# A change to a kernel

A Trainium2 kernel in Tile. Each change is traced through the code before it is run; then its result is given, and at the end why.

## The inputs

From the reference program:

~~~python
D_MODEL = 1024
BATCH = 1
SEQ = 512
DEPTH = 1
DEC_BATCH = 8
DEC_SEQ = 8
PAST_LEN = 4096
PAGE_SIZE = 128
CHUNK = 128
GM_WIDTH = D_MODEL
GM_GROUPS = 8
GM_GROUP_DIM = GM_WIDTH // GM_GROUPS
RET_HEADS = 8
RET_DK = D_MODEL // RET_HEADS
RET_DV = 2 * RET_DK
RET_QK = RET_HEADS * RET_DK
RET_V = RET_HEADS * RET_DV
D_FF = 2816
N_MOD = 9
EPS = 1e-6
ROPE_BASE = 10000.0
IN_SIZES = (GM_WIDTH, GM_WIDTH, RET_QK, RET_QK, RET_V, RET_V, D_MODEL, D_MODEL)
IN_COLS = sum(IN_SIZES)
SPLIT_POINTS = tuple(int(s) for s in np.cumsum(IN_SIZES)[:-1])
kernel_name = "hybrid_gmlp_retention_macaron_adaln_step"
_drawn_inputs = setup_inputs
def setup_inputs(seed: int = 0) -> dict:
    key = jax.random.key(seed)
    ks = jax.random.split(key, 32)
    f32 = jnp.float32
    def nrm(k, shape, scale):
        return jax.random.normal(k, shape, f32) * scale
    def gain(k, shape):
        return 1.0 + 0.02 * jax.random.normal(k, shape, f32)
    return {
        "x_prompt": nrm(ks[0], (BATCH, SEQ, D_MODEL), 1.0),
        "x_sample": nrm(ks[1], (DEC_BATCH, DEC_SEQ, D_MODEL), 1.0),
        "state_ret": nrm(ks[2], (DEPTH, DEC_BATCH, RET_HEADS, RET_DK, RET_DV), 0.5),
        "c_prompt": nrm(ks[3], (BATCH, D_MODEL), 1.0),
        "c_sample": nrm(ks[4], (DEC_BATCH, D_MODEL), 1.0),
        "w_ada": nrm(ks[5], (DEPTH, D_MODEL, N_MOD * D_MODEL), 0.5 * D_MODEL ** -0.5),
        "b_ada": nrm(ks[6], (DEPTH, N_MOD * D_MODEL), 0.01),
        "n1_g": gain(ks[7], (DEPTH, D_MODEL)),
        "w1_gate": nrm(ks[8], (DEPTH, D_MODEL, D_FF), D_MODEL ** -0.5),
        "w1_up": nrm(ks[9], (DEPTH, D_MODEL, D_FF), D_MODEL ** -0.5),
        "w1_down": nrm(ks[10], (DEPTH, D_FF, D_MODEL), D_FF ** -0.5),
        "nm_g": gain(ks[11], (DEPTH, D_MODEL)),
        "w_in": nrm(ks[12], (DEPTH, D_MODEL, IN_COLS), D_MODEL ** -0.5),
        "gm_ln_g": gain(ks[13], (DEPTH, GM_WIDTH)),
        "gm_ln_b": nrm(ks[14], (DEPTH, GM_WIDTH), 0.01),
        "gm_ws": nrm(ks[15], (DEPTH, GM_GROUPS, CHUNK, CHUNK), CHUNK ** -0.5),
        "gm_bs": gain(ks[16], (DEPTH, GM_GROUPS, CHUNK)),
        "w_a": nrm(ks[17], (DEPTH, GM_WIDTH, D_MODEL), GM_WIDTH ** -0.5),
        "w_b": nrm(ks[18], (DEPTH, RET_V, D_MODEL), RET_V ** -0.5),
        "w_o": nrm(ks[19], (DEPTH, D_MODEL, D_MODEL), D_MODEL ** -0.5),
        "n2_g": gain(ks[20], (DEPTH, D_MODEL)),
        "w2_gate": nrm(ks[21], (DEPTH, D_MODEL, D_FF), D_MODEL ** -0.5),
        "w2_up": nrm(ks[22], (DEPTH, D_MODEL, D_FF), D_MODEL ** -0.5),
        "w2_down": nrm(ks[23], (DEPTH, D_FF, D_MODEL), D_FF ** -0.5),
        "final_g": gain(ks[24], (D_MODEL,)),
    }
def setup_inputs(seed=0):
    import zlib
    import numpy as np
    out = dict(_drawn_inputs(seed))
    spreads = {}
    factors = {'n1_g': 8.0,
     'gm_ln_g': 20.668,
     'gm_ln_b': 43.274,
     'gm_bs': 172.276,
     'n2_g': 23.904,
     'final_g': 23.395,
     'w_b': 3.228}
    for name, (base, spread) in spreads.items():
        noise = np.random.default_rng([zlib.crc32(name.encode()), seed]).standard_normal(out[name].shape)
        drawn = base * np.exp(spread * noise) if base else spread * noise
        out[name] = __import__('jax').numpy.asarray(drawn.astype(out[name].dtype))
    for name, factor in factors.items():
        out[name] = (out[name] * factor).astype(out[name].dtype)
    return out
~~~

## The kernel

This version passes the check below. Parts that the changes do not touch are left out, as marked.

~~~python
from contextlib import ExitStack
import concourse.bass as bass
import concourse.tile as tile
from concourse import bass_utils, mybir
from concourse.masks import make_identity
from concourse._compat import with_exitstack
F32 = mybir.dt.float32
F32R = mybir.dt.float32r
AF = mybir.ActivationFunctionType
ALU = mybir.AluOpType
PSUM = bass.MemoryType.PSUM
DRAM = bass.MemoryType.DRAM
P = 128
D = 1024
KC = D // P
# ... lines 16 to 32 left out
GROUPS = (5, 6, 5, 6)
INTO = 28
MID = 45
HALF = (slice(0, H), slice(H, T))
PART = (slice(0, 320), slice(320, T))
PW = (320, T - 320)
BEGIN = """
xt0 xt1 xc0 xt2 xc1 xt3 xc2 xt4 xc3 s5 xt5 xc4 r5 r50 r51 r52 xt6 dg xc5 xt7 xc6 rw xS xc7
rr xr0 xr3 mm0 xr2 M0 tr0 xr1 mm1 m0 nh0 s0 M1 nl0 b00 tr1 b01 m1 wh0 tx0 b10 s1 b11 wl0
N11h0 N11h1 N11l0 N1h0 N11l1 mm2 tx1 N1l0 N1h1 h0a0 T2a1 M2 N1l1 nh1 T2a0 wh1 nl1 tr2 sn0
h1a0 m2 wl1 b20 b21 s2 B21h2 T2b0 B22h2 h0a1 B21l2 T2h0 N3c0 N4c0 N3h0 T2l0 N4h0 N3l0 mm3
B22l2 sn1 N4l0 M3 tr3 h1a1 m3 b30 s3 b31 B21h3 N3c1 p2ah B21l3 T2b1 h0b1 B22h3 p2al p2bh
T2h1 N3h1 N4c1 B22l3 N4h1 p2S h0b0 T2l1 p2U p2bl p2Sh N3l1 h1b0 p2V N4l1 p2Sl e0s0 e0s1 e0m0
e0m1 h1b1 e1a0 p2Uh e1t0 e1s0 p2Ul e1m0 Gh0 P1 e1a1 e1t1 e1s1 Gl0 P2 e1m1 P1s Gh1 Gl1 P5 P6
P5s P6s
"""
INTO_MIX = """
D00 D01 rs00 Wh2 sp00 sq00 ad00 Wl2 D10 rs01 px0 Wh3 sq01 ad01 Wl3 D11 sp01 rs10 sp10 sq10
ad10 Wh6 D20 rs11 Wl6 px1 sq11 sp11 ad11 D21 Wh4 rs20 sq20 Wl4 sp20 ad20 D30 rs21 Wh5 px2
sq21 Wl5 sp21 ad21 D40 rs30 sq30 sp30 ad30 Wh7 Wl7 D50 rs40 sq40 sp40 nh0 ad40 D60 rs50
sq50 nl0 sp50 ad50 wh0 D70 rs60 sq60 sp60 wl0 ad60 D31 rs70 sq70 nh1 sp70 ad70 nl1 D41 rs31
px3 sq31 sp31 rd0 wh1 D51 ad31 rq0 rs41 px4 q00 sq41 wl1 q10 sp41 ad41 q20 D61 rs51 px5 x00 sq51
sp51 ad51 D71 x10 b000 b010 x20 b100 x30 b110 N11h0 rs71 N11h1 rs61 px7 b210 N11l0 px6
sq71 N11l1 sq61 sp61 sp71 b300 ad61 h0a0 b310 b200 ad71 B21h3 B21h2 B21l3 B21l2 rd1 sn0 h0a1
rq1 q01 q11 q21 x01 h0b0 x11 b01 b00 s0 b11 s1 b10 tx0 sn1 tx1 N1h0 x21 h0b1 N1h1 N1l0 N1l1
b20 x31 b21 T2a1 b31 b30 h1a0 s3 e0s1 s2 B22h3 N3c1 B22h2 T2b1 N3h1 B22l2 p2bh T2h1 B22l3
h1a1 p2ah p2bl T2l1 e0s0 e0m0 p2al e0m1 N3l1 h1b0 p2S N4c1 p2U N4h1 T2a0 p2Sh P1 e1t0 T2b0
e1m0 p2Sl T2h0 h1b1 e1a0 T2l0 e1s0 P1s p2V N3c0 p2Uh P2 N4c0 N3h0 p2Ul N4h0 P5 e1a1 N3l0
N4l0 P6 P5s e1s1 N4l1 e1t1 P6s
e1m1
"""
INTO_FFN2 = """
W00 W01 Wh2 rs00 sq00 ad00 Wl2 W10 Wh3 rs01 px0 Wl3 sq01 ad01 W11 Wh4 rs10 sq10 Wl4 ad10 W20
Wh5 rs11 px1 Wl5 sq11 ad11 W21 Wh6 rs20 sq20 Wl6 ad20 W30 Wh7 rs21 px2 sq21 Wl7 ad21 W31
rs30 nh0 sq30 nl0 ad30 W40 rs31 wh0 px3 sq31 wl0 ad31 W50 rs40 nh1 sq40 nl1 ad40 W60 rs50
wh1 sq50 wl1 ad50 W70 rs60 sq60 ad60 W41 rs70 sq70 ad70 rd0 rs41 W51 rq0 px4 q00 sq41 q10
ad41 q20 x10 x00 b100 W61 b110 rs51 b010 x20 px5 N11h1 x30 sq51 b000 N11l1 ad51 b300 N11h0
W71 rs61 b310 N11l0 px6 b200 B21h3 sq61 B21l3 b210 ad61 B21h2 h0a1 rs71 B21l2 px7 sq71 ad71
rd1 sn1 h0a0 rq1 p2bh q01 q11 p2bl q21 x01 h0b1 sn0 x11 b00 s0 b01 b10 s1 b11 tx0 tx1 N1h0
# ... lines 72 to 78 stand in the diff
    nc = tc.nc
    PE, DVE, ACT, POOL = nc.tensor, nc.vector, nc.scalar, nc.gpsimd
    cst = ctx.enter_context(tc.tile_pool(name="cst", bufs=1))
    tp = ctx.enter_context(tc.tile_pool(name="tp", bufs=1))
    pp = ctx.enter_context(tc.tile_pool(name="pp", bufs=8, space=PSUM))
    dr = ctx.enter_context(tc.tile_pool(name="dr", bufs=1, space=DRAM))
    wp = ctx.enter_context(tc.tile_pool(name="wp", bufs=1))
    places = ExitStack()
    def lines(home, shape, **kw):
        n = 1
        for d in shape[1:]:
            n *= d
        t = home.tile([shape[0], -(-n // 16) * 16], F32, **kw)[:, 0:n]
        if len(shape) == 3:
            t = t.rearrange("p (a b) -> p a b", b=shape[2])
        if len(shape) == 4:
            t = t.rearrange("p (a b c) -> p a b c", b=shape[2], c=shape[3])
        return t
    count = [0]
    def nm(s):
        count[0] += 1
        return f"{s}_{count[0]}"
    now = {"wraw": None, "slu": None}
    turn = [0, 0]
    def pool(stack, name, side="left"):
        return stack.enter_context(tc.tile_pool(name=nm(name), bufs=1, side=side, reuse_waits="tile"))
    pool(ctx, "line", "right").tile([P, 24], F32, name="line")
    now["xa"], now["xs1"] = pool(places, "xa"), pool(places, "xs1")
    now["sn"], now["whs"] = pool(places, "sn"), pool(places, "whs")
    def slot(shape, dt=F32):
        turn[1] += 1
        if now["slu"] and turn[1] % (NSLOT + NSLOT2) < NSLOT2:
            return now["slu"].tile(shape, dt, tag="c", name=nm("c"), bufs=NSLOT2)
        return now["sl"].tile(shape, dt, tag="c", name=nm("c"), bufs=now["slots"])
    def nine(home, shape, dt=F32R):
        return now[home].tile(shape, dt, tag="x", name=nm(home), bufs=4 if home == "xa" else 3)
    def nine_w(shape):
        room = 9 * 256 - shape[1] * shape[2] * shape[3]
        return set_in(now["xs1"], shape, room, MID, tag="x", name=nm("xw"), bufs=3)
# ... lines 118 to 120 left out
        return pp.tile([P, 512], F32, tag="ps", name=nm("ps"), bufs=8)
    def set_in(home, shape, room=INTO, at=INTO, **kw):
# ... lines 123 to 125 left out
        t = home.tile([P, n + room], F32R, **kw)[:, at:at + n]
# ... lines 127 to 129 left out
    def raw4(shape):
        turn[0] += 1
        own = now["wraw"] is not None and turn[0] % 4 == 0
        return (now["wraw"] if own else wp).tile(
            [P] + shape, F32, tag="wraw", name=nm("wraw"), bufs=1 if own else 3
        )
    def whl(shape, at=INTO):
        small = len(shape) == 3 and shape[1] == 1
        tag = "whs" if small else "whl"
        return set_in(
            now["whs"] if small else wp, [P] + shape, 64, at + 32 if small else at,
            tag=tag, name=nm(tag), bufs=1 if small else 4,
        )
    def load_raw(src, k0, kc, c0, cols):
        raw = raw4([kc, cols])
        nc.sync.dma_start(
            out=raw, in_=src[k0 * P:(k0 + kc) * P, c0:c0 + cols].rearrange("(k p) c -> p k c", p=P)
        )
        return raw
    def high_low(shape, at=INTO):
        t = whl([2] + shape, at)
        return t[:, 0], t[:, 1]
    def split_w(raw, eng=None, at=INTO):
        hi, lo = high_low(list(raw.shape[1:]), at)
        ACT.copy(out=hi, in_=raw)
        now["lo"] = (eng or DVE).tensor_tensor(out=lo, in0=raw, in1=hi.bitcast(F32), op=ALU.subtract)
        return hi, lo
    def load_w(src, k0, kc, c0, cols, eng=None, at=INTO):
        return split_w(load_raw(src, k0, kc, c0, cols), eng, at)
    def split(hi, lo, src):
        ACT.copy(out=hi, in_=src)
        DVE.tensor_tensor(out=lo, in0=src, in1=hi.bitcast(F32), op=ALU.subtract)
    def run(order, steps):
        traced = nc.cur_bb.bb.instructions
        first = traced[-1]
        for s in order.split():
            steps.pop(s)()
        assert not steps, steps
        at = next(k for k in reversed(range(len(traced))) if traced[k] is first)
# ... lines 169 to 178 left out
    def in_order(insts):
        for p, q in zip(insts, insts[1:]):
            tc.add_manual_dep(
                q.ins, p.ins.name,
                mybir.DependencyInfo(mybir.DependencyClass.NoSync, mybir.DependencyReason.DATA),
                reason="order on one engine",
            )
# ... lines 186 to 209 left out
    xs = [xall[:, c] for c in range(KC)]
    def x2(p):
        return xall[:, 2 * p:2 * p + 2]
    now["hl"] = pool(hreg, "hl", "right")
    now["wraw"] = adas = pool(ffn1, "raw")
# ... lines 215 to 217 left out
    now["ada"], now["M"] = ada_tile, lambda: ada_tile()[:, 0]
# ... lines 219 to 225 left out
    POOL.memset(with_ones, 1.0)
    POOL.tensor_copy(out=onesr, in_=with_ones)
    epsT = lines(cst, [P, 1], name="epsT")
    POOL.memset(epsT, EPS)
# ... lines 230 to 232 left out
    POOL.memset(cs, 0.0)
    xtok = {}
    ss = lines(cst, [P, 2, NT], name="ss")
    POOL.memset(ss, 1.0)
# ... lines 237 to 247 left out
    DVE.tensor_copy(out=cs[:, :, 0:9], in_=psc[:, 0:72].rearrange("p (k c) -> p k c", c=9))
# ... lines 249 to 253 left out
    def ada_copy(ps):
        M = now["M"]()
# ... lines 256 to 268 left out
        DVE.tensor_tensor(out=dst, in0=t if len(dst.shape) == 3 else t.rearrange("p (m j) c -> p m j c", m=2),
                          in1=bias, op=ALU.add)
# ... lines 271 to 274 left out
    def ada_strip(s, pause=0.0):
        ps = bank()
        for kk in range(2):
            ws = [now["ada"]() for _ in range(2)]
# ... lines 279 to 333 left out
    def scaled(idx, f):
        t = lines(cst, [P, KC, 9], tag="gate", name=nm("gate"), bufs=1)
        DVE.tensor_scalar(out=t, in0=mT[:, idx * 8:(idx + 1) * 8, :], scalar1=f, scalar2=None, op0=ALU.mult)
        return t
    def bl(ap):
# ... lines 339 to 341 left out
    class Norm:
        def __init__(self, eng=POOL):
            self.eng, self.all = eng, None
# ... lines 345 to 347 left out
                self.all = tp.tile([P, T], F32, tag="all", name=nm("all"), bufs=1)
# ... lines 349 to 353 left out
        def sum(self, h):
            t = self.t[h].pop(0)
            if self.n[h]:
                (DVE if self.n[h] == KC - 1 else self.eng).tensor_tensor(
# ... lines 358 to 381 left out
    def resid(x, ps, c, h, g):
# ... lines 383 to 387 left out
        if h == 1:
            u = tp.tile([P, NS], F32, tag="s", name=nm("s"), bufs=3)
            DVE.tensor_tensor(out=bl(u), in0=bl(ps[:, w:PW[h]]), in1=bc(g[:, c, 1:9]), op=ALU.mult)
            return lambda: POOL.tensor_tensor(out=x[:, NP:T], in0=x[:, NP:T], in1=u, op=ALU.add)
# ... lines 392 to 396 left out
        ps = bank() if ps is None else ps
# ... lines 398 to 427 left out
    class Operands:
# ... lines 429 to 462 left out
        def lo(self, name, j):
            (hi, lo), src = (t[:, 2 * j:2 * j + 2] for t in op(name)), self.src(name, j)
            if name == "N11":
                DVE.scalar_tensor_tensor(
                    out=lo, in0=src, scalar=-1.0, in1=hi.bitcast(F32), op0=ALU.mult, op1=ALU.subtract
                )
            else:
                DVE.tensor_tensor(out=lo, in0=src, in1=hi.bitcast(F32), op=ALU.subtract)
        def tx(self, j):
# ... lines 472 to 474 left out
            else:
                self.t[j] = now["hl"].tile([P, 2, H], F32, tag="g", name=nm("tx"), bufs=2)
            DVE.tensor_tensor(out=self.t[j], in0=b11, in1=b12, op=ALU.subtract)
        def sums(self, name, j):
            b11, b12, b21, b22 = self.blocks(j)
            out, x, y, o = {
                "T2a": (b11, b11, b12, ALU.subtract), "T2b": (b11, b11, b22, ALU.add),
                "N3c": (b12, b12, b22, ALU.subtract), "N4c": (b21, b21, b11, ALU.subtract),
            }[name]
            DVE.tensor_tensor(out=out, in0=x, in1=y, op=o)
    def operand_steps(O):
        st = {}
        for j in range(2):
            for n in ("T2", "N3", "N4", "N1"):
                st[f"{n}h{j}"] = lambda n=n, j=j: O.hi(n, j)
                st[f"{n}l{j}"] = lambda n=n, j=j: O.lo(n, j)
            for n in ("B21", "B22"):
                st[f"{n}h{j + 2}"] = lambda n=n, j=j: O.hi(n, j)
                st[f"{n}l{j + 2}"] = lambda n=n, j=j: O.lo(n, j)
            st[f"N11h{j}"] = lambda j=j: O.hi("N11", j)
            st[f"N11l{j}"] = lambda j=j: O.lo("N11", j)
# ... lines 496 to 513 left out
    def pair_steps(p, greg):
        st = {}
        def G(i, f):
            if now.get("slf") is not greg:
                greg.close()
                now["sl"], now["slots"], now["slf"] = pool(greg, "slf", "right"), FSLOT, greg
            f(i)
        for i in range(2):
            for n, f in (("nh", "nh"), ("nl", "nl"), ("wh", "wh"), ("wl", "wl"), ("h0a", "h0a"), ("sn", "snaps"),
                         ("h1a", "h1a"), ("h0b", "h0b"), ("h1b", "h1b"), ("e0s", "e0s"), ("e0m", "e0m"),
                         ("e1a", "e1a"), ("e1s", "e1s"), ("e1t", "e1t"), ("e1m", "e1m")):
                st[f"{n}{i}"] = lambda i=i, f=f: getattr(p[i], f)()
            st[f"Gh{i}"] = lambda i=i: G(i, lambda i: p[i].finish_hi())
            st[f"Gl{i}"] = lambda i=i: G(i, lambda i: p[i].finish_lo())
        for n in ("p2ah", "p2al", "p2bh", "p2bl", "p2S", "p2Sh", "p2Sl", "p2U", "p2V", "p2Uh", "p2Ul"):
            st[n] = lambda n=n: getattr(p[2], n[2:])()
        for n, f in (("P1", "p1"), ("P2", "p2"), ("P5", "p5"), ("P6", "p6"), ("P1s", "p1s"), ("P5s", "p5s"), ("P6s", "p6s")):
            st[n] = lambda f=f: getattr(p[2], f)()
        return st
    def prod(ps, w, x, fresh):
        (wh, wl), (xh, xl) = w, x
        for j in range(4):
            for z, (s, m) in enumerate(((wh, xh), (wh, xl), (wl, xh))):
                PE.matmul(
                    ps[:, :H], lhsT=s[:, j * P:(j + 1) * P], rhs=m[:, j, :],
                    start=fresh and j == 0 and z == 0, stop=j == 3 and z == 2, skip_group_check=True,
                )
        tick(cost(4))
    def snap(ps, t=None):
        if t is None:
            t = now["sn"].tile([P, H], F32, tag="sn", name=nm("sn"), bufs=3)
        ACT.copy(out=t, in_=ps[:, :H])
        return t
    class Weights:
        def put_hi(self, names, src, neg=False):
            hl = whl([2, len(names), 512])
            if neg:
                ACT.activation(out=hl[:, 0], in_=src, func=AF.Copy, scale=-1.0)
            else:
                ACT.copy(out=hl[:, 0], in_=src)
            self.hl[names] = hl, src, neg
        def put_lo(self, names):
            hl, src, neg = self.hl[names]
            if neg:
                now["lo"] = DVE.scalar_tensor_tensor(
                    out=hl[:, 1], in0=src, scalar=-1.0, in1=hl[:, 0].bitcast(F32), op0=ALU.mult, op1=ALU.subtract
                )
            else:
                now["lo"] = DVE.tensor_tensor(out=hl[:, 1], in0=src, in1=hl[:, 0].bitcast(F32), op=ALU.subtract)
            for i, m in enumerate(names):
                self.w[m] = (hl[:, 0, i], hl[:, 1, i])
        def block_of(self, dst, i, z):
            src, c0 = self.cols[i]
            nc.sync.dma_start(
                out=dst, in_=src[z * 4 * P:(z + 1) * 4 * P, c0:c0 + P].rearrange("(k p) c -> p k c", p=P)
            )
        def finish_hi(self):
            self.G = slot([P, T], F32R), slot([P, T], F32R)
            ACT.copy(out=self.G[0], in_=self.g)
        def finish_lo(self):
            DVE.tensor_tensor(out=self.G[1], in0=self.g, in1=self.G[0].bitcast(F32), op=ALU.subtract)
        def gated(self):
            return now["hl"].tile([P, T], F32, tag="g", name=nm("g"), bufs=2)
    class Plain(Weights):
        def __init__(self, cols, n):
            self.cols, self.n, self.g, self.w, self.hl, self.raw = cols, n, None, {}, {}, []
            for z in range(2):
                t = raw4([2, 4, P])
                for i in range(2):
                    self.block_of(t[:, i], i, z)
                self.raw.append(t.rearrange("p m k c -> p m (k c)"))
        def nh(self):
            self.put_hi(("n11", "n21"), self.raw[0], True)
        def nl(self):
            self.put_lo(("n11", "n21"))
        def wh(self):
            self.put_hi(("a12", "a22"), self.raw[1])
        def wl(self):
            self.put_lo(("a12", "a22"))
        def h0a(self):
            self.A = [bank() for _ in range(2)]
            for ps, w in zip(self.A, ("n11", "n21")):
                prod(ps, self.w[w], op("N11"), True)
        def snaps(self):
            self.s = [snap(ps, half() if self.n and i else None) for i, ps in enumerate(self.A)]
        def h1a(self):
            self.D = [bank() for _ in range(2)]
            for ps, w in zip(self.D, ("n11", "n21")):
                prod(ps, self.w[w], op("N1"), True)
        def h0b(self):
            for ps, w in zip(self.A, ("a12", "a22")):
                prod(ps, self.w[w], op("B21"), False)
        def h1b(self):
            for ps, w in zip(self.D, ("a12", "a22")):
                prod(ps, self.w[w], op("B22"), False)
        def e0s(self):
            self.g = self.g or self.gated()
            ACT.activation(out=self.g[:, HALF[0]], in_=self.A[0][:, :H], func=AF.Silu)
        def e0m(self):
            g = self.g[:, HALF[0]]
            DVE.tensor_tensor(out=g, in0=self.A[1][:, :H], in1=g, op=ALU.mult)
        def e1a(self):
            self.g = self.g or self.gated()
            DVE.tensor_tensor(out=self.g[:, HALF[1]], in0=self.D[0][:, :H], in1=self.s[0], op=ALU.add)
        def e1s(self):
            ACT.activation(out=self.g[:, HALF[1]], in_=self.g[:, HALF[1]], func=AF.Silu)
        def e1t(self):
            self.t = half()
            DVE.tensor_tensor(out=self.t, in0=self.D[1][:, :H], in1=self.s[1], op=ALU.add)
        def e1m(self):
            g = self.g[:, HALF[1]]
            DVE.tensor_tensor(out=g, in0=g, in1=self.t, op=ALU.mult)
    class Pair(Weights):
        def __init__(self, cols):
            self.cols, self.w, self.hl = cols, {}, {}
            self.p, self.q = (raw4([2, 4, P]) for _ in range(2))
            for t, m, i, z in ((self.p, 0, 0, 0), (self.q, 1, 1, 0), (self.p, 1, 1, 1), (self.q, 0, 0, 1)):
                self.block_of(t[:, m], i, z)
            self.p, self.q = (t.rearrange("p m k c -> p m (k c)") for t in (self.p, self.q))
        def ah(self):
            self.put_hi(("a11", "a22"), self.p)
        def al(self):
            self.put_lo(("a11", "a22"))
        def bh(self):
            self.put_hi(("a12",), self.q[:, 0:1])
        def bl(self):
            self.put_lo(("a12",))
        def S(self):
            DVE.tensor_tensor(out=self.p[:, 1], in0=self.q[:, 1], in1=self.p[:, 1], op=ALU.add)
            DVE.tensor_tensor(out=self.q[:, 1], in0=self.q[:, 1], in1=self.p[:, 0], op=ALU.add)
        def U(self):
            DVE.tensor_tensor(out=self.p[:, 0], in0=self.p[:, 1], in1=self.p[:, 0], op=ALU.add)
        def Sh(self):
            self.put_hi(("s2", "s1"), self.p)
        def Sl(self):
            self.put_lo(("s2", "s1"))
        def V(self):
            DVE.tensor_tensor(out=self.q[:, 0], in0=self.p[:, 0], in1=self.q[:, 0], op=ALU.add)
        def Uh(self):
            self.put_hi(("s4", "s3"), self.q)
        def Ul(self):
            self.put_lo(("s4", "s3"))
        def splits(self):
            for f in (self.ah, self.al, self.bh, self.bl, self.S, self.U, self.Sh, self.Sl, self.V, self.Uh, self.Ul):
                f()
        def p1(self):
            self.A = bank()
            prod(self.A, self.w["a11"], op("N11"), True)
        def p1s(self):
            self.s1 = snap(self.A)
        def p2(self):
            self.C = bank()
            prod(self.C, self.w["a12"], op("B21"), True)
        def e2(self):
            self.g = self.gated()
            g = self.g[:, HALF[0]]
            DVE.tensor_tensor(out=g, in0=self.C[:, :H], in1=self.s1, op=ALU.subtract)
            ACT.activation(out=g, in_=g, func=AF.Silu)
        def p5(self):
            self.D = bank()
            prod(self.D, self.w["s1"], op("N1"), True)
        def p5s(self):
            self.s5 = snap(self.D)
        def p6(self):
            prod(self.A, self.w["s2"], op("T2"), False)
        def p6s(self):
            self.s2 = snap(self.A)
        def p3(self):
            prod(self.D, self.w["s4"], op("B22"), False)
            g = self.g[:, HALF[1]]
            DVE.tensor_tensor(out=g, in0=self.D[:, :H], in1=self.s2, op=ALU.subtract)
            ACT.activation(out=g, in_=g, func=AF.Silu)
        def p7(self):
            prod(self.A, self.w["s3"], op("N3"), False)
            self.t = half()
            DVE.tensor_tensor(out=self.t, in0=self.A[:, :H], in1=self.s5, op=ALU.subtract)
        def e7(self):
            g = self.g[:, HALF[1]]
            DVE.tensor_tensor(out=g, in0=g, in1=self.t, op=ALU.mult)
        def p4(self):
            prod(self.A, self.w["a22"], op("N4"), False)
            g = self.g[:, HALF[0]]
            DVE.tensor_tensor(out=g, in0=self.A[:, :H], in1=g, op=ALU.mult)
            self.finish_hi()
            self.finish_lo()
    class Plain2(Plain):
        def __init__(self, cols, n, out, post):
            super().__init__(cols, n)
# ... lines 702 to 714 left out
    class Pair2(Pair):
        def __init__(self, cols, out, post):
            super().__init__(cols)
            self.out, self.post = out, post
        def less(self, i, h, ps, t):
            out = self.out(i, h)
            DVE.tensor_tensor(out=out, in0=ps[:, :H], in1=t, op=ALU.subtract)
            self.post(i, h, out)
        def e2(self):
            self.less(0, 0, self.C, self.s1)
        def p3(self):
            prod(self.D, self.w["s4"], op("B22"), False)
            self.less(0, 1, self.D, self.s2)
# ... lines 728 to 733 left out
    held = []
    def behind():
        while held:
            held.pop(0)()
    def stream(p, begun=False):
        if not begun:
            p.splits()
            p.p1()
            p.p1s()
            p.p2()
        behind()
        p.e2()
        if not begun:
            p.p5()
            p.p5s()
            p.p6()
            p.p6s()
        p.p3()
        p.p7()
        held.append(p.p4)
    class Down:
        def __init__(self, wd, f0, n, home):
            self.wd, self.f0, self.n, self.home = wd, f0, n, home
            self.raw, self.w = {}, {}
        def load(self, c):
            if c not in self.raw:
                self.raw[c] = load_raw(self.wd, self.f0, self.n, c * P, P)
        def hi(self, c):
            self.load(c)
            hl = self.home(c, [P, 2, self.n, P])
            ACT.copy(out=hl[:, 0], in_=self.raw[c])
            self.w[c] = hl[:, 0], hl[:, 1]
        def lo(self, c):
            hi, lo = self.w[c]
            DVE.tensor_tensor(out=lo, in0=self.raw[c], in1=hi.bitcast(F32), op=ALU.subtract)
        def __getitem__(self, c):
            if c not in self.w:
                self.hi(c)
                self.lo(c)
            return self.w[c]
    def home_wd(c, shape):
# ... lines 775 to 781 stand in the diff
            if i < FC:
                if i > 2:
                    p[i] = Pair(((wg, i * P), (wu, i * P)))
                    p[i].splits()
                    p[i].p1()
                    p[i].p1s()
                    p[i].p2()
                p[i].e2()
            if i in ends:
                gi = ends.index(i)
                f0, n = i - GROUPS[gi], GROUPS[gi]
                W = Down(wd, f0, n, home if i == FC else home_wd)
                W[0]
                W[1]
# ... lines 796 to 801 stand in the diff
                p[i].p6()
                p[i].p6s()
            if i == FC:
                held = {}
                for c, h in LAST[:3]:
                    held[c, h] = proj(W[c], G, h, kc=n, ks=range(n - 1))
                def product(c, h):
                    if (c, h) in held:
                        return proj(W[c], G, h, kc=n, ks=[n - 1], ps=held[c, h])
                    return proj(W[c], G, h, kc=n)
                last_down(W, product)
            elif i in ends:
                for c, h in PLAIN:
                    resid_all(xs[c], proj(W[c], G, h, kc=n), c, h, gate())
                    tick(cost(n))
                G = []
            if i < FC:
                p[i].p3()
                p[i].p7()
                p[i].e7()
    w1 = a["w1_gate"][0], a["w1_up"][0]
    a1 = lines(cst, [P, KC, 9], tag="gain", name="a1", bufs=2)
    parts = [First(0), First(1)]
    def cols(w, f):
        return (w[0], f * P), (w[1], f * P)
    pairs = {0: Plain(cols(w1, 0), 0)}
    parts.append(First(2))
    pairs[1] = Plain(cols(w1, 1), 1)
    parts.append(First(3))
    pairs[2] = Pair(cols(w1, 2))
    junk = ada_tile()
    for i in range(2):
        for n in range(NT):
            m = P if n < 4 else NS
            ACT.activation(
                out=junk[0:m, i], in_=xtok[n, i], func=AF.Square, accum_out=ss[0:m, i, n:n + 1]
            )
    psS = bank()
    psX = {}
    def turn_x(c):
# ... lines 842 to 851 left out
    rowr = tp.tile([P, T], F32, tag="all", name="rowr", bufs=1)
# ... lines 853 to 880 left out
    steps = {**operand_steps(Late()), **pair_steps(pairs, greg)}
    for c in range(KC):
        steps[f"xt{c}"] = lambda c=c: turn_x(c)
        steps[f"xc{c}"] = lambda c=c: DVE.tensor_copy(out=xs[c][:, 0:NP], in_=psX[c])
    steps["s5"] = lambda: DVE.tensor_tensor(out=s5, in0=ss[:, 0], in1=ss[:, 1], op=ALU.add)
    steps["r5"] = lambda: ACT.activation(out=r5, in_=s5, func=AF.Abs_reciprocal_sqrt, scale=1.0 / D, bias=epsT)
    steps["r50"] = lambda: DVE.scalar_tensor_tensor(
        out=t5, in0=r5, scalar=-0.5 / D, in1=r5, op0=ALU.mult, op1=ALU.mult)
    steps["r51"] = lambda: DVE.scalar_tensor_tensor(
        out=t5, in0=s5, scalar=D * EPS, in1=t5, op0=ALU.add, op1=ALU.mult)
    steps["r52"] = lambda: DVE.scalar_tensor_tensor(out=r5, in0=t5, scalar=1.5, in1=r5, op0=ALU.add, op1=ALU.mult)
    steps["dg"], steps["rw"], steps["rr"] = diagonals, rows, rows_out
    steps["xS"] = lambda: DVE.tensor_copy(
        out=xall[:, :, NP:T], in_=psS[:, 0:KC * NS].rearrange("p (c t) -> p c t", c=KC))
    for p in range(4):
        steps[f"mm{p}"], steps[f"M{p}"], steps[f"tr{p}"], steps[f"m{p}"] = (
            parts[p].mm, parts[p].copy, parts[p].turn, parts[p].add)
        steps[f"xr{p}"] = lambda p=p: O1().x(p, rowr, slice(0, T))
        for c in range(2):
            steps[f"b{p}{c}"] = lambda p=p, c=c: O1().b(2 * p + c, slice(0, NP))
    run(BEGIN, steps)
# ... lines 902 to 919 left out
    def stream_slots():
        if "stream" not in now:
            greg.close()
            hreg.close()
            now["stream"] = now["sl"], now["slots"] = pool(ffn1, "sls"), SSLOT
    class Kept:
# ... lines 926 to 934 left out
        def post(self, i, h, src):
# ... lines 936 to 940 left out
            if not self.left[i]:
                POOL.dma_start(out=self.dst(i), in_=self[i])
# ... lines 943 to 958 left out
    def last_down1(W, product):
        finish(rest)
        gate, g, ps, rest_of = gate1m(), a2(), {}, {}
# ... lines 962 to 965 left out
        steps = {}
        for c in (2, 3, 6, 4, 5, 7):
            W.load(c)
            steps[f"Wh{c}"] = lambda c=c: W.hi(c)
            steps[f"Wl{c}"] = lambda c=c: W.lo(c)
        w = rg(0), rg(1)
        p = {i: Plain2(w[i][0], i, w[i][1].out, w[i][1].post) for i in range(2)}
        pairs[3] = p[2] = pair2(qk(0))
        steps.update(operand_steps(O))
        ends = pair_steps(p, None)
        for n in ("Gh0", "Gl0", "Gh1", "Gl1"):
            ends.pop(n)
        steps.update(ends)
        for c, h in LAST:
            def d(c=c, h=h):
                ps[c, h] = product(c, h)
            def rs(c=c, h=h):
                rest_of[c] = resid(xs[c], ps[c, h], c, h, gate)
            steps[f"D{c}{h}"], steps[f"rs{c}{h}"] = d, rs
            steps[f"sq{c}{h}"] = lambda c=c, h=h: n2.square(xs[c], h)
            steps[f"ad{c}{h}"] = lambda h=h: n2.sum(h)
            steps[f"sp{c}{h}"] = lambda c=c, h=h: nc.scalar.dma_start(out=x1d[:, c, HALF[h]], in_=xs[c][:, HALF[h]])
            if h:
                steps[f"px{c}"] = lambda c=c: rest_of[c]()
        for h in range(2):
            norm_steps(steps, n2, O, h)
            def q2(h=h):
                n2.q(2, h)
                POOL.dma_start(out=rowd[:, HALF[h]], in_=n2.r[h])
            steps[f"q2{h}"] = q2
        run(INTO_MIX, steps)
    gate1m = memo(gate1)
    ffn(xs, *w1, a["w1_down"][0], gate1m, pairs, home1, last_down1)
    stream(pairs[3], True)
# ... lines 1000 to 1003 left out
    def operands_of_values():
        g = a2()
        row = tp.tile([P, T], F32, tag="all", name=nm("row"), bufs=1)
        POOL.dma_start(out=row, in_=rowd)
        come = []
        for c in range(KC + 1):
            if c < KC:
                come.append(slot([P, T]))
                POOL.dma_start(out=come[c], in_=x1d[:, c])
# ... lines 1013 to 1017 left out
            in_order([now["lo"], DVE.tensor_tensor(out=t, in0=t, in1=row, op=ALU.mult)])
# ... lines 1019 to 1022 left out
            for m, op in ((g[:, c, 1:9], ALU.mult), (mT[:, 24 + c, 1:9], ALU.add)):
                DVE.tensor_tensor(out=bl(t[:, NP:T]), in0=bl(t[:, NP:T]), in1=bc(m), op=op)
# ... lines 1025 to 1027 left out
            DVE.tensor_tensor(out=X[c][1], in0=t, in1=X[c][0].bitcast(F32), op=ALU.subtract)
# ... lines 1029 to 1040 left out
    def mix_pools():
# ... lines 1042 to 1044 left out
        now["wraw"] = None
        now["sl"], now["slots"] = pool(tok_pools, "slt"), NSLOT
# ... lines 1047 to 1049 left out
        POOL.memset(qdS, 0.0)
# ... lines 1051 to 1058 left out
        POOL.memset(tks["mv"], 1.0)
        tks["hs"] = hs = rt.tile([P, KC, P], F32R, name="hs")
        for i in range(KC // 2):
            for z in range(2):
                POOL.tensor_copy(
# ... lines 1064 to 1070 left out
    def rotary(x):
        rope, y = tks["rope"], slot([P, T])
        in_order([
            now["lo"], DVE.tensor_tensor(out=y[0:64], in0=x[64:128], in1=rope[64:128, 1], op=ALU.mult)
        ])
        DVE.tensor_tensor(out=y[64:128], in0=x[0:64], in1=rope[0:64, 1], op=ALU.mult)
        DVE.tensor_tensor(out=x, in0=x, in1=rope[:, 0], op=ALU.mult)
        POOL.tensor_tensor(out=x, in0=x, in1=y, op=ALU.add)
# ... lines 1079 to 1106 left out
        ps = bank()
# ... lines 1108 to 1115 left out
        DVE.tensor_tensor(out=rvs, in0=ps[:, :DV], in1=sw[:, :DV], op=ALU.add)
        tick(16 * 0.109)
        return rv, rvs
    def core(hd, q, k, rg, rv, rvs, OB):
# ... lines 1120 to 1122 left out
        ps = bank()
# ... lines 1124 to 1131 left out
        ps = bank()
        PE.matmul(ps[0:NS, 0:NS], lhsT=k[:, NP:T], rhs=q[:, NP:T], start=True, stop=True)
        scs = rt.tile([NS, NS], F32, tag="scs", name=nm("scs"), bufs=2)
        DVE.tensor_tensor(out=scs, in0=ps[0:NS, 0:NS], in1=hc[0:NS, P:P + NS], op=ALU.mult)
        qd = slot([P, T])
        POOL.tensor_tensor(
# ... lines 1138 to 1140 left out
        POOL.tensor_tensor(
# ... lines 1142 to 1145 left out
        ps = bank()
# ... lines 1147 to 1152 left out
        POOL.tensor_copy(
            out=k2[:, :, 0:2], in_=k[:, NP:T].rearrange("p (z t) -> p z t", z=2).unsqueeze(1).broadcast_to([P, 2, 2, 32])
        )
        POOL.tensor_copy(
            out=k2[:, :, 2:4], in_=k[:, NP:T].rearrange("p (g t) -> p g t", g=2).unsqueeze(2).broadcast_to([P, 2, 2, 32])
        )
        ps = bank()
# ... lines 1160 to 1165 left out
        for g in range(2):
            zk, zv = slice(64 + 32 * g, 96 + 32 * g), slice(96 - 32 * g, 128 - 32 * g)
            c = kx[zk, g * P:(g + 1) * P]
            DVE.scalar_tensor_tensor(
                out=c, in0=ps[zk, g * P:(g + 1) * P], scalar=hc[zk, 329:330], in1=c.bitcast(F32),
                op0=ALU.mult, op1=ALU.subtract,
            )
            DVE.tensor_tensor(out=vx[zv, g], in0=rvs[zk], in1=vx[zk, g].bitcast(F32), op=ALU.subtract)
        km = [slot([P, 4, P], F32R) for _ in range(2)]
        for g in range(2):
            POOL.tensor_tensor(
# ... lines 1177 to 1192 left out
        POOL.dma_start(out=a["ret_state_prompt"][0, 0, hd], in_=S[3])
# ... lines 1194 to 1208 left out
        for e in range(2):
# ... lines 1210 to 1213 left out
            in_order(ins)
# ... lines 1215 to 1229 left out
            in_order(ins)
# ... lines 1231 to 1233 left out
        DVE.tensor_tensor(out=sq[0], in0=sq[0], in1=sq[1], op=ALU.add)
# ... lines 1235 to 1239 left out
        ps = [bank() for _ in range(2)]
# ... lines 1241 to 1243 left out
        r = tp.tile([P, T], F32, tag="all", name=nm("r"), bufs=1)
# ... lines 1245 to 1249 left out
        for j in range(4):
# ... lines 1251 to 1255 left out
            s2 = S0[j].rearrange("p b e -> p (b e)")
            DVE.scalar_tensor_tensor(out=s2, in0=s2, scalar=lg[hd] ** LS, in1=p2, op0=ALU.mult, op1=ALU.add)
            POOL.dma_start(
# ... lines 1259 to 1261 left out
        DVE.scalar_tensor_tensor(out=u, in0=r, scalar=-0.5 / DV, in1=r, op0=ALU.mult, op1=ALU.mult)
# ... lines 1263 to 1266 left out
        DVE.scalar_tensor_tensor(out=r, in0=u, scalar=1.5, in1=r, op0=ALU.add, op1=ALU.mult)
        for e in range(2):
            POOL.tensor_tensor(out=o[e], in0=o[e], in1=rg[e], op=ALU.mult)
# ... lines 1270 to 1275 left out
    def out_b(hds, j, wb, cs=None):
# ... lines 1277 to 1279 left out
        for c in cs or range(n):
# ... lines 1281 to 1286 left out
            if hds[0] == 0:
                POOL.dma_start(out=dst, in_=t)
            else:
                POOL.dma_start(out=dst, in_=t, accum_op=ALU.add)
# ... lines 1291 to 1333 left out
    def layer_norm():
        mv, var, rs, t5 = (tks[n] for n in ("mv", "var", "rs", "t5"))
        lo = now["lo"]
        for n in range(NT):
            m = P if n < 4 else NS
            in_order([lo, DVE.bn_aggr(out=mv[0:m, n, :], in_=tks["stats"][0:m, n])])
        DVE.tensor_scalar(out=var, in0=mv[:, :, 1], scalar1=EPS, scalar2=None, op0=ALU.add)
# ... lines 1341 to 1353 left out
        def store():
            m, i, n, t = done.pop()
            POOL.dma_start(out=vd[0:m, i, n], in_=t)
            if n == 4:
                POOL.dma_start(out=vout[:, i * 512:(i + 1) * 512], in_=t)
        for i in range(2):
            lng, lnb = gains[i]
            for n in range(NT):
                m = P if n < 4 else NS
                t = v[n, i]
                DVE.scalar_tensor_tensor(
                    out=t, in0=t, scalar=mv[0:m, n, 0:1], in1=lng[0:m], op0=ALU.subtract, op1=ALU.mult
# ... lines 1366 to 1376 left out
    def gate_u(g, wu):
        t = slot([P, T])
        for h in range(2):
            ps = proj(wu, X, h)
            ACT.activation(out=t[:, PART[h]], in_=ps[:, :PW[h]], func=AF.Gelu_apprx_tanh)
            tick(cost(KC))
        POOL.dma_start(out=ud[:, g], in_=t)
# ... lines 1384 to 1393 left out
        DVE.tensor_tensor(out=mixers[i], in0=mixers[i], in1=mixers[4][:, 0:P].unsqueeze(1).broadcast_to([P, 4, P]), op=ALU.mult)
# ... lines 1395 to 1414 left out
    for hd in range(HEADS):
# ... lines 1416 to 1420 left out
        q, k, *gates = rows.pop(hd)
# ... lines 1422 to 1454 left out
    def mix(g):
        gs = slice(g % 4 * P, (g % 4 + 1) * P)
        w, b, wd8 = mixers[g // 4][:, g % 4], mixers[2 + g // 4][:, g % 4], mixers[6]
        ps = bank()
# ... lines 1459 to 1467 left out
        DVE.tensor_tensor(
            out=bl(t[:, NP:T]), in0=bl(p2[:, 0:NS]),
            in1=b[:, 0:LS].unsqueeze(1).broadcast_to([P, NB, LS]), op=ALU.add,
        )
        (POOL if g % 2 else DVE).tensor_tensor(out=t, in0=t, in1=us[g], op=ALU.mult)
# ... lines 1473 to 1490 left out
    now["slu"] = pool(tok_pools, "slu")
# ... lines 1492 to 1497 left out
    def last_b(j):
        wb = load_w(a["w_b"][0], 2 * HEADS - 2, 2, j * 512, 512, at=MID)
        for c in range(4 * j, 4 * j + 4):
# ... lines 1501 to 1504 left out
            POOL.tensor_tensor(out=acc[c], in0=acc[c], in1=sb[c], op=ALU.mult)
    fetch_gates(range(4))
    now["xa"] = xx
# ... lines 1508 to 1517 left out
    late = []
    def merge(c, h):
        t = sa[c][:, PART[h]]
        DVE.tensor_tensor(out=t, in0=t, in1=acc[c][:, PART[h]], op=ALU.add)
        split(X[c][0][:, PART[h]], X[c][1][:, PART[h]], t)
    for pr in ([0], [1], [2], [3], [4], [5], [6, 7]):
        W = {c: load_w(a["w_a"][0], 0, KC, c * P, P, at=MID) if c else first_a for c in pr}
# ... lines 1525 to 1531 left out
                DVE.tensor_tensor(out=t, in0=ps[:, :PW[h]], in1=t, op=ALU.mult)
                if len(pr) == 2:
                    merge(c, h)
                tick(cost(KC))
        if len(pr) == 1:
            late.append(pr[0])
        if pr[0] in (1, 3):
            last_b(pr[0] // 2)
        if pr[0] == 2:
            fetch_gates(range(4, KC))
        if pr[0] > 1:
            for c in late[:1 if pr[0] < 5 else KC]:
                late.remove(c)
                for h in range(2):
                    merge(c, h)
    def x2(p):
        return xt2[p]
    finish()
    now["slu"] = None
    tok_pools.close()
    ffn2, st = ExitStack(), ExitStack()
    hreg, greg = ExitStack(), ExitStack()
    xp = pool(st, "xp2", "right")
    for p in range(KC // 2):
        xt2.append(xp.tile([P, 2, T], F32, tag="x", name=nm("x2"), bufs=4))
        nc.sync.dma_start(out=xt2[p], in_=x1d[:, 2 * p:2 * p + 2, :])
    xs = [xt2[c // 2][:, c % 2] for c in range(KC)]
    now["xs1"], now["sn"], now["whs"] = pool(ffn2, "xs1"), pool(ffn2, "sn"), pool(ffn2, "whs")
    now["wraw"] = pool(ffn2, "raw")
    ops.clear()
    now["hl"] = pool(hreg, "hl", "right")
    hb_pool = pool(greg, "hb", "right")
    ops["near"] = ("N11", "B21", "B22")
    n3 = Norm()
    O = Operands(gain(7, 2), 6, hb_pool)
    g2 = mT[:, 40:48, :]
    wg, wu = a["w2_gate"][0], a["w2_up"][0]
    warm(AF.Abs_reciprocal_sqrt)
    for c in range(2, KC):
        Wo.load(c)
# ... lines 1572 to 1577 stand in the diff
        steps[f"Wl{c}"] = lambda c=c: Wo.lo(c)
    for c, h in LAST:
        def d(c=c, h=h):
            psO[c, h] = proj(Wo[c], X, h)
        def rs(c=c, h=h):
            rest_of[c] = resid(xs[c], psO[c, h], c, h, g2)
        steps[f"W{c}{h}"], steps[f"rs{c}{h}"] = d, rs
        steps[f"sq{c}{h}"] = lambda c=c, h=h: n3.square(xs[c], h)
        steps[f"ad{c}{h}"] = lambda h=h: n3.sum(h)
        if h:
            steps[f"px{c}"] = lambda c=c: rest_of[c]()
    for h in range(2):
        norm_steps(steps, n3, O, h)
    run(INTO_FFN2, steps)
    n4 = Norm()
    tok = {}
    def tok_part(n, cs):
        m = P if n < 4 else NS
        for c in cs:
            if c % 4 == 0:
                tok[n, c // 4] = bank()
            PE.transpose(
                tok[n, c // 4][0:m, c % 4 * P:(c % 4 + 1) * P], in_=xs[c][:, n * P:n * P + m], identity=ident
            )
    def tok_end(n):
        m = P if n < 4 else NS
        cl = slice(n * P, n * P + m)
        ps = bank()
        PE.matmul(ps[0:m, 0:2], lhsT=n4.all[:, cl], rhs=ones[:, 0:2], start=True, stop=True)
        r = tp.tile([m, 1], F32, tag="rf", name=nm("rf"), bufs=5)
        t = tp.tile([m, 1], F32, tag="tf", name=nm("tf"), bufs=5)
        ACT.activation(out=r, in_=ps[0:m, 0:1], func=AF.Abs_reciprocal_sqrt, scale=1.0 / D, bias=epsT[0:m])
        DVE.scalar_tensor_tensor(out=t, in0=r, scalar=-0.5 / D, in1=r, op0=ALU.mult, op1=ALU.mult)
        DVE.scalar_tensor_tensor(out=t, in0=ps[0:m, 0:1], scalar=D * EPS, in1=t, op0=ALU.add, op1=ALU.mult)
        DVE.scalar_tensor_tensor(out=r, in0=t, scalar=1.5, in1=r, op0=ALU.add, op1=ALU.mult)
        dst = a["y_prompt"][0, cl] if n < 4 else a["y_sample"].rearrange("b l d -> (b l) d")
        out = raw4([2, 512])
        for i in range(2):
            y = out[0:m, i]
            if i == 0:
                ACT.activation(out=y, in_=tok[n, i][0:m], func=AF.Copy, scale=r)
            else:
                DVE.tensor_scalar(out=y, in0=tok[n, i][0:m], scalar1=r, scalar2=None, op0=ALU.mult)
            nc.sync.dma_start(out=dst[:, i * 512:(i + 1) * 512], in_=y)
    def early_tokens():
        for n in range(2):
            tok_part(n, range(KC))
            tok_end(n)
            yield 0.0
    def after2(c, h):
        n4.add(xs[c], h)
        ACT.activation(out=xs[c][:, HALF[h]], in_=xs[c][:, HALF[h]], func=AF.Copy, scale=vec[:, 96 + c:97 + c])
        if c == KC - 1 and h == 0:
            start(early_tokens(), 4.0)
        if h == 1 and c in (5, 6):
            for n in range(2, NT):
                tok_part(n, range(5) if c == 5 else (5,))
    gate2 = memo(lambda: scaled(8, 0.5))
    def last_down2(W, product):
        warm(AF.Abs_reciprocal_sqrt)
        ahead = {(0, 0): 2, (0, 1): 3, (1, 0): 6, (1, 1): 7, (2, 1): 4, (3, 1): 5}
        for c, h in LAST:
            if (c, h) in ahead:
                W[ahead[c, h]]
# ... lines 1642 to 1648 stand in the diff
    for n in range(2, NT):
        tok_end(n)
    greg.close()
    ffn2.close()
    hreg.close()
    st.close()
    xxreg.close()
_OUTS = [
    ("y_prompt", (1, NP, D)),
    ("y_sample", (NB, LS, D)),
    ("ret_state_prompt", (1, 1, HEADS, P, DV)),
    ("ret_state_sample", (1, NB, HEADS, P, DV)),
    ("gmlp_v_sample", (1, NB, LS, D)),
]
_PLAIN = ["x_prompt", "x_sample", "state_ret", "w_ada", "w1_gate", "w1_up", "w1_down",
          "w_in", "gm_ln_g", "gm_ln_b", "gm_bs", "w_a", "w_b", "w_o", "w2_gate", "w2_up", "w2_down"]
def shape_constants():
    import numpy as np
    f32 = np.float32
    inv = (10000.0 ** (-np.arange(64) / 64)).astype(f32)
    pos = np.concatenate([np.arange(NP), np.tile(4096 + np.arange(LS), NB)]).astype(f32)
    ang = (pos[None, :] * inv[:, None]).astype(f32).astype(np.float64)
    rope = np.zeros((P, 2, T), f32)
    rope[0:64, 0], rope[64:128, 0] = np.cos(ang), np.cos(ang)
    rope[0:64, 1], rope[64:128, 1] = np.sin(ang), -np.sin(ang)
    hconst = np.zeros((HEADS, P, 338), f32)
    i = np.arange(P)
    j = np.arange(NS)
    scale = P ** -0.5
    for h in range(HEADS):
        g = 1.0 - 2.0 ** (-5 - h)
        d = i[None, :] - i[:, None]
        hconst[h, :, 0:P] = np.where(d >= 0, g ** np.maximum(d, 0), 0.0) * scale
        d = j[None, :] - j[:, None]
        same = (j[None, :] // LS) == (j[:, None] // LS)
        hconst[h, 0:NS, P:P + NS] = np.where((d >= 0) & same, g ** np.maximum(d, 0), 0.0) * scale
        hconst[h, :, 192:320] = (g ** (i + 1.0))[None, :]
        hconst[h, :, 320:328] = (g ** (np.arange(LS) + 1.0))[None, :]
        hconst[h, :, 328] = g ** (P - 1.0 - i) * scale
# ... lines 1688 to 1723 left out
~~~

## The check

Each version is built for the chip and then run in the instruction-level simulator with its race detector on. The run must end, and the outputs must be finite and agree with the reference within bounds. A version can fail by a data race, a semaphore race, a deadlock, NaN or inf, wrong values, a read of memory that it has not written, or a refusal by the build. The simulator fills memory that was never written with NaN and refuses most reads of bytes that still belong to an earlier tile. Tile gives a tile its slot at its first write; tiles of one tag take their slots in the order in which the code first writes them, while other ready work may be reordered; a deadlock over slots is found when the kernel is built.

## Change 1, to the kernel above

~~~diff
--- before.py
+++ after.py
@@ -72,7 +72,7 @@
 h0b0 x31 N1h1 N1l0 b31 b30 N1l1 T2a0 s3 h1a0 x21 T2a1 e0s0 s2 B22h3 N3c1 b20 e0m0 e0s1 h1a1
 B22l3 p2ah T2b1 N3h1 e0m1 p2al b21 T2h1 B22h2 T2b0 P2 B22l2 T2h0 N3l1 h1b1 p2S N3c0 p2U N3h0
 N4c0 p2Sh h1b0 p2V N4h0 N3l0 e1a1 p2Sl e1s1 T2l1 P1 e1a0 p2Uh e1t0 T2l0 e1s0 P5 p2Ul P1s
-N4c1 P6 P5s N4l0 N4h1 e1t1 N4l1 P6s e1m1 e1m0 Gh1 Gh0 Gl1 Gl0
+N4c1 P6 P5s N4l0 N4h1 e1t1 N4l1 P6s e1m1 e1m0 Gh1 Gh0
 """
 @with_exitstack
 def layer_kernel(ctx: ExitStack, tc: tile.TileContext, a):
@@ -775,7 +775,7 @@
         return set_in(now["hl"], shape, 64, MID, tag="wd", name=nm("wd"), bufs=2)
     def home_whl(c, shape):
         return home_wd(c, shape) if c in (0, 1, 4, 5) else whl(shape[1:], MID)
-    def ffn(xs, wg, wu, wd, gate, p, home, last_down):
+    def ffn(xs, wg, wu, wd, gate, p, home, last_down, late=()):
         ends = [sum(GROUPS[:i + 1]) for i in range(len(GROUPS))]
         G = [p[0].G, p[1].G]
         for i in range(2, FC + 1):
@@ -796,6 +796,9 @@
             if i > 2:
                 p[i - 1].p4()
                 G.append(p[i - 1].G)
+            if i == 4:
+                for k in late:
+                    p[k].finish_lo()
             if 2 < i < FC:
                 p[i].p5()
                 p[i].p5s()
@@ -1572,6 +1575,8 @@
     w2 = wg, wu
     pairs = {0: Plain(cols(w2, 0), 0), 1: Plain(cols(w2, 1), 1), 2: Pair(cols(w2, 2))}
     steps = {**operand_steps(O), **pair_steps(pairs, greg)}
+    for k in range(2):
+        steps.pop(f"Gl{k}")
     psO, rest_of = {}, {}
     for c in range(2, KC):
         steps[f"Wh{c}"] = lambda c=c: Wo.hi(c)
@@ -1642,7 +1647,7 @@
             resid_all(xs[c], product(c, h), c, h, gate2())
             after2(c, h)
             tick(cost(W.n))
-    ffn(xs, wg, wu, a["w2_down"][0], gate2, pairs, home_whl, last_down2)
+    ffn(xs, wg, wu, a["w2_down"][0], gate2, pairs, home_whl, last_down2, (0, 1))
     finish()
     for n in range(2, NT):
         tok_part(n, (6, 7))
~~~

### Trace

1. The hunks, in order:
   - `INTO_FFN2` loses `Gl1 Gl0`.
   - `ffn` gains `late=()`.
   - At `i == 4`, after `p[i - 1].p4()`, it calls `p[k].finish_lo()` for each `k` in `late`. This touches tag "c" (the G operands) and tag "g" in `now["hl"]`, `bufs=2`.
   - `steps.pop(f"Gl{k}")` runs for both plain pairs.
   - The second `ffn` call passes `(0, 1)`.

2. Does the step bookkeeping still close? `run` pops each name in the order and then asserts that `steps` is empty. `Gl0` and `Gl1` have left both the dictionary and the printed end of `INTO_FFN2`. `BEGIN` keeps its own `Gl0` and `Gl1`, and its dictionary is built separately. The first `ffn` call passes no `late`, so its loop is empty there. The parameter hides the outer list `late` only inside `ffn`. Names close.

3. Are the low halves written, in code order, before they are read? `GROUPS = (5, 6, 5, 6)` gives `ends = [5, 11, 16, 22]`. The first `proj(W[c], G, h, kc=n)` is traced at `i = 5`. The two `finish_lo` calls are traced at `i = 4`, so G[0][1] and G[1][1] precede their first reader. Operands are legal: DVE reads `self.g` and `self.G[0].bitcast(F32)` and writes an F32R slot, exactly the operation that `Gl` performed.

4. What does the delayed call keep alive? `finish_lo` reads `in0=self.g`. That tile comes from `gated()`: `now["hl"].tile([P, T], F32, tag="g", ..., bufs=2)`. In the second feed-forward, `e0s` or `e1a` of pair 0 and pair 1 take the two buffers. Before the change both were last read by `Gl1` and `Gl0` in `INTO_FFN2`. Now both stay live until the calls at `i = 4`.

5. First trip, `i = 2`: the code goes straight to `p[i].e2()`. `Pair.e2` calls `self.gated()` and writes the new tile with `DVE.tensor_tensor(out=g, in0=self.C[:, :H], in1=self.s1, op=ALU.subtract)`. That is a third live "g" tile on two buffers. Its first write needs the release of pair 0's or pair 1's g, and each release depends on every accessor of that tile, `finish_lo` included.

6. Could the scheduler pull a late `finish_lo` ahead of `e2`, since its inputs are ready? The hi half and g exist by then, and the instruction has no data dependence on pair 2. What remains is its output slot. `self.G = slot([P, T], F32R), slot([P, T], F32R)` names both tiles in `finish_hi`, but a slot is given at the first write. The lo tile is first written by `finish_lo` itself, so its place in tag "c" is where `finish_lo` stands in the code.

7. Order of first writes in tag "c" of the "slf" pool that `G` opened:
   - `Gh1`: G[1][0]. `Gh0`: G[0][0].
   - `i = 3`: `p[2].p4()` calls `finish_hi` and `finish_lo`, giving pair 2 hi, then pair 2 lo.
   - `i = 4`: `p[3].p4()` gives pair 3 hi and lo; only then come pair 0 lo and pair 1 lo.

   `now["slu"]` is None after `tok_pools.close()`, so `slot` cannot send these tiles elsewhere. The printed lines give no value for `FSLOT`, but a larger count would not alter this order.

8. Following the order: pair 0 lo may be first written only after pair 2 hi. Pair 2 hi is `ACT.copy(out=self.G[0], in_=self.g)` and reads pair 2's g. Pair 2's g cannot be written before pair 0's or pair 1's g is released. Those releases need pair 0 lo or pair 1 lo. Both candidates stand behind pair 2 hi, so either buffer closes the circle.

9. Could an earlier tenant of tag "g" loosen this? A branch of `tx` draws from tag "g" with `bufs=2`, which could only add users. Pair 3 asks for a fourth g at `i = 3`, also before the late calls. Neither provides a third buffer. The first feed-forward keeps both `Gl` steps inside `BEGIN` and is unaffected.

10. Weighing: data order, operands and bookkeeping hold. The cycle lies in slots: g of pair 2 waits for the late lo writes, which wait in tag "c" behind pair 2's own G. It holds on every schedule that respects first-write order and would be met when the kernel is built, before any value or race can be looked at. The forecast is a deadlock.

Verdict before the run: it deadlocks (chance of passing: 4 in 100).

### Result

The version deadlocked.

~~~text
DeadlockException: Deadlock detected!
Tile g_2102_14847 (needed by I-14848, InstTensorTensor from kernel.py::670) is waiting for a slot of tag 'g' of pool 'hl_1990' (bufs=2); all of that tag's slots are held by g_2078_14647, g_2080_14656.
Tile sn_2117_14962 (needed by I-14963, InstTensorCopy from kernel.py::545) is waiting for a slot of tag 'sn' of pool 'sn_1987' (bufs=3); all of that tag's slots are held by sn_2093_14811, sn_2096_14833, sn_2111_14914.
Tile wraw_2167_15364 (needed by I-15365, InstDMACopy from kernel.py::145) is waiting for a slot of tag 'wraw' of pool 'raw_1989' (bufs=1); all of that tag's slots are held by wraw_2137_15138.
Tile whl_2125_15026 (needed by I-15027, InstTensorCopy from kernel.py::553) is waiting for a slot of tag 'whl' of pool 'wp' (bufs=4); all of that tag's slots are held by whl_2106_14885, whl_2109_14898, whl_2122_15013, whl_2124_15022.
Tile ps_2132_15079 (needed by I-15080, InstMatmult from kernel.py::537) is waiting for a slot of tag 'ps' of pool 'pp' (bufs=8); all of that tag's slots are held by ps_2086_14697, ps_2089_14777, ps_2092_14797, ps_2110_14901, ps_2112_14916, ps_2116_14949, ps_2126_15029, ps_2128_15044.
Tile wraw_2172_15406 (needed by I-15407, InstDMACopy from kernel.py::145) is waiting for a slot of tag 'wraw' of pool 'wp' (bufs=3); all of that tag's slots are held by wraw_2121_15008, wraw_2136_15137, wraw_2162_15322.
Tile wd_2163_15324 (needed by I-15325, InstTensorCopy from kernel.py::764) is waiting for a slot of tag 'wd' of pool 'hl_1990' (bufs=2); all of that tag's slots are held by wd_2147_15192, wd_2149_15197.
If the tiles on a line above must be live at the same time, raise bufs= for their tag or give some of them another tag.
  line 1725, in kernel: with _tile.TileContext(nc) as tc:
~~~

## Trying a fix

Steps 5 to 8 found it: `g_2102_14847`, wanted by I-14848, is pair 2's third "g"; `g_2078_14647` and `g_2080_14656` hold both buffers for the calls under `if i == 4:`. Each late low split can be put ahead of the `e2` needing its buffer: one at `i = 2`, one at `i = 3`.

~~~diff
--- before.py
+++ after.py
@@ -787,4 +787,6 @@
                     p[i].p1s()
                     p[i].p2()
+                if i - 2 < len(late):
+                    p[late[i - 2]].finish_lo()
                 p[i].e2()
             if i in ends:
@@ -797,7 +799,4 @@
                 p[i - 1].p4()
                 G.append(p[i - 1].G)
-            if i == 4:
-                for k in late:
-                    p[k].finish_lo()
             if 2 < i < FC:
                 p[i].p5()
~~~

Pair 0 low is now first written before pair 2's `e2`, and pair 1 low before pair 3's `e2`. Both precede pair 2's G in tag "c", so each "g" request finds a release and no circle remains. Both still precede the first reader at `i = 5`, and no tile is added. The left-out `half` and `FSLOT` leave some risk of a hidden second fault, though earlier writes of the same tiles make one unlikely. Chance of passing: 88 in 100.

The patched version passed the check.

The run confirms that both calls placed before `e2` let the build finish and the outputs agree; the patched version was not run on a chip. It cures the fault for the check, at the price of a shorter delay: `i = 2` and `i = 3` in place of `i = 4`. On the printed lines no instruction is traced between `run(INTO_FFN2, steps)` and the call at `i = 2`, so pair 0's low split is back at about its old place and only pair 1's is still delayed, past pair 2's `e2`. That pairs 0 and 1 own the two held tiles is read from code order, since the message names no pair. The run tested the staggering as a whole, so neither call is proven alone.

## Why change 1 failed

The rule that decides the case is the stated one that tiles of one tag are first written in code order. A ready instruction may be reordered, but not past an earlier first write in its own tag, so the low splits could not move ahead of pair 2's G. The message names no tag "c" tile; that link comes from the code and the rule.

Before the change `Gl1 Gl0` at the end of `INTO_FFN2` protected these lines: both buffers of tag "g" had their last readers before `ffn` asked for another. The other listed waits, such as 'sn', 'ps' and 'wd', are likely work queued behind the circle.

On a chip. The build stops while the instructions are being ordered, so no program exists and nothing reaches a chip.

The trace in hindsight. The forecast was right, for the right cause. Steps 5, 7 and 8 decided it, and they hold: a third g on two buffers, the tag "c" order, and the closing of the circle through `finish_hi`. Step 9's remark on `tx` rests on a partly left-out branch, though the verdict does not need it. `FSLOT` is not printed; the absence of any tag "c" line among the slot shortages fits step 7's view that order, not count, holds the late writes. The patched version bears this out: it moves only the place of the two `finish_lo` calls, changes no `bufs=`, and passes.

To carry over. When the last read of a tile in a small ring is moved later, count the requests for that ring in between, and check whether anything, such as the moved instruction's own output tag, forces it behind one of those requests or behind work that depends on one.
